# A change to a kernel

A Trainium2 kernel in raw Bass. Each change is traced through the code before it is run; then its result is given, and at the end why.

## The inputs

From the reference program:

~~~python
D_MODEL = 1024
BATCH = 1
SEQ = 512
DEPTH = 2
CHUNK = 64
HEAD_DIM = 64
NORM_EPS = 1e-6
D_RWKV = D_MODEL // 2
N_RWKV_HEADS = D_RWKV // HEAD_DIM
D_CONV = D_MODEL // 2
CONV_WIDTH = 31
LORA_DECAY = 64
LORA_ICLR = 64
LORA_GATE = 128
GN_EPS = 1e-5 * HEAD_DIM
CONV_LN_EPS = 1e-5
COLS_RWKV = 3 * D_RWKV + LORA_DECAY + LORA_ICLR + LORA_GATE
COLS_A = COLS_RWKV + 2 * D_CONV
N_FOX_HEADS = D_MODEL // HEAD_DIM
D_FOX = N_FOX_HEADS * HEAD_DIM
COLS_C = 4 * D_FOX + N_FOX_HEADS
Q_BLOCK = 128
D_FF = 2816
N_A_LAYERS = (DEPTH + 1) // 2
N_C_LAYERS = DEPTH // 2
GRID_W = 64
ROPE_THETA = 10000.0
EPS = 1e-6
MLA_HEADS = 6
MLA_NOPE = 64
MLA_ROPE = 32
MLA_V = 64
MLA_Q_RANK = 256
MLA_KV_RANK = 128
GQA_HEADS = 6
GQA_KV_HEADS = 2
GQA_DIM = 64
GMLP_GROUPS = 4
GMLP_DIM = 64
GMLP_CHUNK = 128
W_A = MLA_HEADS * MLA_V
W_B = GQA_HEADS * GQA_DIM
W_C = GMLP_GROUPS * GMLP_DIM
D_MIX = W_A + W_B + W_C
D_IN = 1568
MEM_TOKENS = 256
MEM_HEADS = 4
MEM_DIM = 128
CONV_W = 3
def setup_inputs(seed=0):
    out = dict(first_inputs(seed))
    for name, value in second_inputs(seed + 1).items():
        if name != "x":
            out[name + "_2"] = value
    return out
def setup_inputs(seed=0):
    import zlib
    import numpy as np
    out = dict(_drawn_inputs(seed))
    spreads = {}
    factors = {'a_lnx_g': 5.072,
     'c_q_norm_g': 7.198,
     'c_k_norm_g': 7.938,
     'mla_q_norm_2': 8.0,
     'gqa_q_norm_2': 8.0,
     'gqa_k_norm_2': 8.0,
     'gmlp_v_norm_2': 5.163,
     'gmlp_b_s_2': 5.412,
     'mem_x_norm_2': 8.0,
     'mem_kv_norm_2': 8.0,
     'ffn_conv_b_2': 8.0}
    for name, (base, spread) in spreads.items():
        noise = np.random.default_rng([zlib.crc32(name.encode()), seed]).standard_normal(out[name].shape)
        drawn = base * np.exp(spread * noise) if base else spread * noise
        out[name] = __import__('jax').numpy.asarray(drawn.astype(out[name].dtype))
    for name, factor in factors.items():
        out[name] = (out[name] * factor).astype(out[name].dtype)
    return out
~~~

## The kernel

This version passes the check below. Parts that the changes do not touch are left out, as marked.

~~~python
from contextlib import ExitStack
import numpy as np
import concourse.bass as bass
from concourse import mybir
ALU = mybir.AluOpType
ACT = mybir.ActivationFunctionType
AX = mybir.AxisListType
F32 = mybir.dt.float32
F32R = mybir.dt.float32r
P128 = 128
T = 512
TT = T // P128
D = 1024
DT = D // P128
# ... lines 15 to 17 left out
C = 32
NCH = T // C
NH = 8
NHP = NH // 2
CONVW = 31
MEM = 256
# ... lines 24 to 29 left out
            ("fb", 1), ("cqg", 1), ("ckg", 1),
            ("mixn", 16), ("memxn", 16), ("memkvn", 16), ("ffnn", 16), ("fin", 8),
            ("mqn", 4), ("mkvn", 2), ("vn", 4), ("on", 16),
            ("fcw", 2 * 3 * 2 * FT), ("fcb", 2 * 2 * FT)]
VEC_OFF = {}
NVEC = 0
for _n, _c in VEC_SPEC:
    VEC_OFF[_n] = NVEC
    NVEC += _c
CON_SPEC = [("ident", 128), ("ones", 128), ("blk", 128), ("causal", 128), ("mlow", C), ("mup", C),
            ("mupi", C), ("mupin", C), ("reset", T), ("cosa", TT * 16), ("sina", TT * 16),
            ("cosb", TT * 32), ("sinb", TT * 32)]
CON_OFF = {}
NCON = 0
for _n, _c in CON_SPEC:
    CON_OFF[_n] = NCON
    NCON += _c
ZC = 1312
ZP = ZC // 4
# ... lines 49 to 55 stand in the diff
PIECES = {k: sum(n * m for n, m in g) for k, g in GROUPS.items()}
def build(nc, dram, out, phases, final=True):
    ctx = ExitStack()
    with ctx:
        def sb(name, shape, dt=F32):
            t = ctx.enter_context(nc.sbuf_tensor(name, shape, dt))
            place[name] = nc.sbuf_base - 4 * int(np.prod(shape[1:]))
            return t
        place = {}
        def as_f32r(name, t, of):
            return nc.alloc_sbuf_tensor_at(name, list(t.shape), F32R, offset=place[of])
        X = sb("X", [128, DT, T])
        H = sb("H", [128, DT, T])
        SC = sb("SC", [128, DT, T])
        HID = sb("HID", [128, FT, T])
        RAW = sb("RAW", [128, 2, PIECE])
        WHI = sb("WHI", [128, 2, PIECE], F32R)
        WLO = sb("WLO", [128, 2, PIECE], F32R)
        WK = sb("WK", [128, 38, T])
        RS = sb("RS", [128, 2, T])
        VEC = sb("VEC", [128, NVEC])
        VH = sb("VH", [128, 96])
        OMU = sb("OMU", [128, 18])
# ... lines 79 to 81 left out
        PS = ctx.enter_context(nc.psum_tensor("PS", [128, 8, 512], F32))
        H_LO, HID_LO, WK_R = as_f32r("H_LO", H, "H"), as_f32r("HID_LO", HID, "HID"), as_f32r("WK_R", WK, "WK")
        XHI = 30
        sems = {}
        def S(name):
            if name not in sems:
                sems[name] = ctx.enter_context(nc.semaphore(name))
            return sems[name]
# ... lines 90 to 94 left out
        ident, ones, blk = con("ident"), con("ones"), con("blk")
        def flat(region, a, n):
            return region[:].rearrange("p u t -> p (u t)")[:, a * T:a * T + n]
        plan = []
        base = {"P": 0, "N": 0, "norm": 0, "made": 0, "post": 0, "unit": 0, "mix": 0, "hidden": 0}
        counts = {}
        for kind, idx in phases:
# ... lines 102 to 105 left out
            base["N"] += PIECES[kind]
            base["norm"] += 1
            base["made"] += kind not in LATE_ROOT
            base["post"] += kind in ("ffn", "mixa", "mixc")
            base["hidden"] += kind in ("ffn", "ffnc")
            base["mix"] += {"ffn": 0, "ffnc": 0, "mem": 4}.get(kind, DT)
            base["unit"] += {"mixc": 16 * TT, "mixb": 12 * TT, "mem": 4 * TT}.get(kind, 0)
        NP_, NT, NN = base["P"], base["N"], base["norm"]
        def wait_x(eng, pos, k):
# ... lines 115 to 118 left out
            if kind in ("ffn", "mixa", "mixc"):
                eng.wait_ge(S("x_post"), DT * b["post"] + k + 1)
            else:
                eng.wait_ge(S("panel_out"), b["P"] + PANELS[kind] - DT + k + 1)
        def group(b, kind, g):
            gs = GROUPS[kind]
            return (b["P"] + sum(n for n, _ in gs[:g]), b["N"] + sum(n * m for n, m in gs[:g]), *gs[g])
        def panels(eng, where, body, start=0, count=None):
# ... lines 127 to 132 left out
            if pairs > 1:
                with eng.Fori(0, pairs) as i:
                    for j in range(2):
                        P, N = P0 + e + j, N0 + (e + j) * per
                        body(Panel(P, N, i * 2 + (e + j), i * 2 + P, i * (2 * per) + N, i * per + N // 2))
# ... lines 138 to 141 left out
        def load_pieces(sp, where, src):
            def one(p):
                for s_ in range(where[3]):
                    if p.P0 >= 2 or p.N0 + s_ >= 2:
                        sp.wait_ge(S("w_lo"), p.N + (s_ - 1))
                    w = src(p.e, s_)
                    d = RAW[:, p.nslot(s_), 0:w.shape[-1]]
                    sp.dma_start(d, w).then_inc(S(f"raw_loaded{p.nslot(s_)}"), 16)
            panels(sp, where, one)
        def split_hi(act, slot, half, m):
            act.wait_ge(S(f"raw_loaded{slot}"), half * 16 + 16)
            if not isinstance(m, int) or m >= 2:
                act.wait_ge(S("piece_done"), m - 1)
            nc.scalar.activation(WHI[:, slot, :], RAW[:, slot, :], ACT.Copy).then_inc(S("w_hi"), 1)
        def split_lo(dve, slot, half, m):
            dve.wait_ge(S("w_hi"), m + 1)
            nc.vector.tensor_tensor(WLO[:, slot, :], RAW[:, slot, :], WHI[:, slot, :].bitcast(F32), ALU.subtract).then_inc(S("w_lo"), 1)
        def ahead(split, eng, p, s_):
            if isinstance(p.N, int) and p.N + s_ + 2 >= NT:
                return
            split(eng, p.nslot(s_), p.nhalf(s_) + 1, p.N + (s_ + 2))
        def pe_bank(pe, p):
            if p.P0 >= 2:
                pe.wait_ge(S("panel_out"), p.P - 1)
        def bank(slot, i=0):
            return PS[:, 4 * slot + i, :]
        def feature_hi(pe, p, s_, hi, ks, first, i=0, n=T, fresh=None):
            slot = p.nslot(s_)
            pe.wait_ge(S("w_lo"), p.N + (s_ + 1))
            for b_, k in enumerate(ks):
                w, o = slice(128 * b_, 128 * b_ + 128), PS[:, 4 * p.slot + i, 0:n]
                if fresh:
                    pe.wait_ge(S(fresh[0]), fresh[2] + k + 1)
                pe.matmul(o, WHI[:, slot, w], hi(k), start=(first and b_ == 0), stop=False)
                pe.matmul(o, WLO[:, slot, w], hi(k), start=False, stop=False)
        def feature_lo(pe, p, s_, lo, ks, last, i=0, n=T, fresh=None):
            for b_, k in enumerate(ks):
                w, o = slice(128 * b_, 128 * b_ + 128), PS[:, 4 * p.slot + i, 0:n]
                if fresh:
                    pe.wait_ge(S(fresh[1]), fresh[2] + k + 1)
                mm = pe.matmul(o, WHI[:, p.nslot(s_), w], lo(k), start=False, stop=(last and b_ == len(ks) - 1))
            mm.then_inc(S("piece_done"), 1)
        def feature_piece(pe, p, s_, hi, lo, ks, first, last, i=0, n=T, fresh=None):
            feature_hi(pe, p, s_, hi, ks, first, i, n, fresh)
# ... lines 186 to 196 left out
        def token_piece(pe, p, s_, hi, lo, ks, cols, first, last, tiles=TT, fresh=None):
            slot = p.nslot(s_)
            pe.wait_ge(S("w_lo"), p.N + (s_ + 1))
            for part in range(2):
                for t in range(tiles):
                    o = PS[:, 4 * p.slot + t, 0:cols]
                    for b_, k in enumerate(ks):
# ... lines 204 to 206 left out
                        if part == 0:
                            pe.matmul(o, hi(k, t), WHI[:, slot, w], start=(first and b_ == 0), stop=False)
                            pe.matmul(o, hi(k, t), WLO[:, slot, w], start=False, stop=False)
                        else:
                            mm = pe.matmul(o, lo(k, t), WHI[:, slot, w], start=False, stop=(last and b_ == len(ks) - 1))
            mm.then_inc(S("piece_done"), 1)
        def input_gain(kind, idx):
            if kind in ("ffn", "mixa", "mixc"):
                return lambda k: vec("ng", gain_row(kind, idx) + k)
            name = {"mixb": "mixn", "mem": "memxn", "ffnc": "ffnn"}[kind]
            return lambda k: vec(name, idx * DT + k)
        def gain_row(kind, idx):
            l = {"mixa": 0, "mixc": 1}.get(kind, idx // 2)
            return (l * 6 + (2 if kind != "ffn" else 4 * (idx % 2))) * DT
        def late(pos):
            return pos < len(plan) and plan[pos][0] in LATE_ROOT
# ... lines 223 to 232 left out
        def norm_add(pe, P0, k, first):
            mm = pe.matmul(bank(P0 % 2, 3), ones, SC[:, k, :], start=first, stop=(k == DT - 1))
            if k == DT - 1:
                mm.then_inc(S("norm_sum"), 1)
# ... lines 237 to 242 left out
        def early(pos):
            return pos > 0 and plan[pos - 1][0] in ("mixb", "mem", "ffnc")
        def norm_act(act, pos, n, P0, split=True):
# ... lines 246 to 248 left out
            if pos == 0:
                split_hi(act, 0, 0, 0)
                split_hi(act, 1, 0, 1)
            act.wait_ge(S("norm_sum"), n + 1)
            nc.scalar.activation(RS[:, 0, :], bank(P0 % 2, 3), ACT.Sqrt, bias=eps[:, 0:1], scale=1.0 / D).then_inc(S("norm_root"), 1)
# ... lines 254 to 273 left out
        def late_root_dve(dve, n, gain):
# ... lines 275 to 279 left out
            nc.vector.reciprocal(RS[:, 1, :], RS[:, 0, :]).then_inc(S("norm_recip"), 1)
            dve.wait_ge(S("norm_recip"), n + 1)
        def norm_dve(dve, n, gain, split=True):
            dve.wait_ge(S("norm_root"), n + 1)
            nc.vector.reciprocal(RS[:, 1, :], RS[:, 0, :]).then_inc(S("norm_recip"), 1)
            dve.wait_ge(S("norm_recip"), n + 1)
            for k in range(DT):
                nc.vector.scalar_tensor_tensor(out=H[:, k, :], in0=X[:, k, :], scalar=gain(k), in1=RS[:, 1, :],
# ... lines 288 to 303 left out
        def out_pieces(kind):
            nk = {"ffn": FT, "ffnc": FT, "mem": 4}.get(kind, DT)
# ... lines 306 to 309 left out
        def out_product(pe, kind, p, hi, lo, fresh):
            pe_bank(pe, p)
            ks = out_pieces(kind)
            for s_, k in enumerate(ks):
                feature_piece(pe, p, s_, hi, lo, k, s_ == 0, s_ == len(ks) - 1, fresh=fresh if p.is_first() else None)
        def out_done(eng, p, kind):
            eng.wait_ge(S("piece_done"), p.N + len(out_pieces(kind)))
        def post_pe(pe, kind, where, m, hi, lo, fresh):
            for d in range(DT):
                out_product(pe, kind, out_panel(where, d), hi, lo, fresh)
            pe.wait_ge(S("post_running"), (DT - 2) * (m + 1))
            pe.matmul(PS[:, 3, :], ones, SC[:, 0, :], start=True, stop=False)
            pe.wait_ge(S("post_squares"), DT * (m + 1))
            pe.matmul(PS[:, 3, :], ones, SC[:, DT - 1, :], start=False, stop=True).then_inc(S("post_sum"), 1)
# ... lines 324 to 327 left out
        def post_act(act, kind, where, m, pos):
            for d in range(DT):
                p = out_panel(where, d)
                for s_ in range(len(out_pieces(kind)) - 1):
                    ahead(split_hi, act, p, s_)
# ... lines 333 to 335 left out
                nc.scalar.activation(F[:, d, :], bank(p.slot), ACT.Copy).then_inc(S("panel_out"), 1)
                act.wait_ge(S("panel_out"), p.P + 1)
                nc.scalar.activation(SC[:, d, :], F[:, d, :], ACT.Square).then_inc(S("post_squares"), 1)
                ahead(split_hi, act, p, len(out_pieces(kind)) - 1)
            act.wait_ge(S("post_sum"), m + 1)
            nc.scalar.activation(RS[:, 0, :], PS[:, 3, :], ACT.Sqrt, bias=eps[:, 0:1], scale=1.0 / D).then_inc(S("post_root"), 1)
        def post_dve(dve, kind, where, m, gain):
            for d in range(DT):
                last = len(out_pieces(kind)) - 1
                for s_ in range(last):
                    ahead(split_lo, dve, out_panel(where, d), s_)
                running(dve, "post_running", (DT - 2) * m, "post_squares", DT * m, d - 1)
                ahead(split_lo, dve, out_panel(where, d), last)
            dve.wait_ge(S("post_root"), m + 1)
            nc.vector.reciprocal(RS[:, 1, :], RS[:, 0, :]).then_inc(S("post_recip"), 1)
            dve.wait_ge(S("post_recip"), m + 1)
            for k in range(DT):
                nc.vector.scalar_tensor_tensor(out=F[:, k, :], in0=F[:, k, :], scalar=gain(k), in1=RS[:, 1, :],
# ... lines 354 to 356 left out
        def res_pe(pe, kind, where, hi, lo, fresh):
            for d in range(DT):
                out_product(pe, kind, out_panel(where, d), hi, lo, fresh)
        def res_act(act, kind, where, after):
            last = len(out_pieces(kind)) - 1
            for d in range(DT):
                p = out_panel(where, d)
                for s_ in range(last):
                    ahead(split_hi, act, p, s_)
# ... lines 366 to 369 left out
                if d < DT - 1 or not after:
                    ahead(split_hi, act, p, last)
            if after:
                norm_square(act, after[0], DT - 1)
                ahead(split_hi, act, p, last)
        def res_dve(dve, kind, where, after):
            for d in range(DT):
                p, last = out_panel(where, d), len(out_pieces(kind)) - 1
                for s_ in range(last):
                    ahead(split_lo, dve, p, s_)
                out_done(dve, p, kind)
                nc.vector.tensor_tensor(X[:, d, :], X[:, d, :], bank(p.slot), ALU.add).then_inc(S("panel_out"), 1)
# ... lines 382 to 399 left out
        def ffn_act(act, n, b):
            def one(p):
                ahead(split_hi, act, p, 0)
                act.wait_ge(S("gate_scaled"), p.e + (FT * n + 1))
                gate = SC[:, p.slot, :]
                nc.scalar.activation(gate, gate, ACT.Silu).then_inc(S("silu_done"), 1)
                ahead(split_hi, act, p, 1)
                act.wait_ge(S("hidden_made"), p.e + (FT * b["hidden"] + 1))
                nc.scalar.activation(at_tile(WK_R, 8, p.e), at_tile(HID, 0, p.e), ACT.Copy).then_inc(S("hidden_hi"), 1)
            panels(act, group(b, "ffn", 0), one, 0, 2)
            panels(act, group(b, "ffn", 0), one, 2)
        def ffn_dve(dve, n, b):
            def one(p):
                gate, up = SC[:, p.slot, :], SC[:, 2 + p.slot, :]
                ahead(split_lo, dve, p, 0)
                dve.wait_ge(S("piece_done"), p.N + 1)
                nc.vector.tensor_tensor(gate, bank(p.slot), RS[:, 1, :], ALU.mult).then_inc(S("gate_scaled"), 1)
                ahead(split_lo, dve, p, 1)
                dve.wait_ge(S("piece_done"), p.N + 2)
                nc.vector.tensor_tensor(up, bank(p.slot, 1), RS[:, 1, :], ALU.mult).then_inc(S("panel_out"), 1)
                dve.wait_ge(S("panel_out"), p.P + 1)
                dve.wait_ge(S("silu_done"), p.e + (FT * n + 1))
                nc.vector.tensor_tensor(at_tile(HID, 0, p.e), gate, up, ALU.mult).then_inc(S("hidden_made"), 1)
                dve.wait_ge(S("hidden_hi"), p.e + (FT * b["hidden"] + 1))
                nc.vector.tensor_tensor(at_tile(HID_LO, 0, p.e), at_tile(HID, 0, p.e), at_tile(WK_R, 8, p.e).bitcast(F32),
                                        ALU.subtract).then_inc(S("hidden_lo"), 1)
# ... lines 426 to 435 left out
        env = dict(nc=nc, S=S, X=X, H=H, SC=SC, HID=HID, WK=WK, WK_R=WK_R, H_LO=H_LO, HID_LO=HID_LO, XHI=XHI, RS=RS, VEC=VEC, VH=VH, OMU=OMU,
# ... lines 437 to 439 left out
                   h_hi=h_hi, h_lo=h_lo, h_hi_t=h_hi_t, h_lo_t=h_lo_t, ahead=ahead, split_hi=split_hi, split_lo=split_lo,
# ... lines 441 to 450 left out
        def _(sp):
# ... lines 452 to 455 left out
            for pos, (kind, idx, n, b) in enumerate(plan):
                if kind == "ffn":
# ... lines 458 to 460 left out
            sp.wait_ge(S("norm_made") if final else S("panel_out"), DT * (base["made"] + 1) if final else NP_)
# ... lines 462 to 467 left out
        def _(pool):
            for i, v in enumerate((EPS, 1.0, GN_EPS, LN_EPS)):
                nc.gpsimd.memset(eps[:, i:i + 1], v).then_inc(S("eps_set"), 1)
            for pos, (kind, idx, n, b) in enumerate(plan):
                if not early(pos):
                    norm_pairs(pool, b["norm"])
                if kind != "ffn" and "pool" in mods[kind]:
# ... lines 475 to 478 left out
        def _(act):
            act.wait_ge(S("eps_set"), 4)
            act.wait_ge(S("vec_loaded"), 16)
            for pos, (kind, idx, n, b) in enumerate(plan):
                norm_act(act, pos, b["norm"], b["P"])
                if kind == "ffn":
# ... lines 485 to 496 left out
        def _(dve):
# ... lines 498 to 504 left out
            split_lo(dve, 0, 0, 0)
            split_lo(dve, 1, 0, 1)
            for pos, (kind, idx, n, b) in enumerate(plan):
# ... lines 508 to 510 left out
                if kind == "ffn":
# ... lines 512 to 522 left out
        def _(pe):
            pe.wait_ge(S("const_loaded"), 16)
            for pos, (kind, idx, n, b) in enumerate(plan):
                norm_pe(pe, pos, b["norm"], b["P"])
                where = group(b, kind, len(GROUPS[kind]) - 1)
                if kind == "ffn":
# ... lines 529 to 532 left out
                if kind == "ffnc":
# ... lines 534 to 536 left out
                hi, lo = lambda k: WK_R[:, hi0 + k, :], lambda k: H_LO[:, k, :]
                fresh = "mix_hi", "mix_lo", b["mix"]
                if kind in ("mixa", "mixc"):
                    post_pe(pe, kind, where, b["post"], hi, lo, fresh)
                else:
                    res_pe(pe, kind, where, hi, lo, fresh)
            if final:
                norm_pe(pe, len(plan), NN, NP_)
def at_tile(region, first, e):
    return region[:, first + e, :] if isinstance(e, int) else region[:, e + first, :]
class Panel:
    def __init__(self, P0, N0, e, P, N, half):
        self.P0, self.N0, self.e, self.P, self.N, self.half = P0, N0, e, P, N, half
        self.slot = P0 % 2
# ... lines 551 to 566 left out
def attention(env, spec):
    S, PS, AS, nc, ident = env["S"], env["PS"], env["AS"], env["nc"], env["ident"]
    units, scale = spec["units"], spec["scale"]
    N = len(units)
    def stat(i, U):
        return AS[:, i, U % 8:U % 8 + 1]
    def pe(pe, U0):
        def scores(u):
# ... lines 575 to 580 left out
            mm = pe.matmul(o, spec["q"](h, t), spec["k"](h, n), start=True, stop=extra is None)
            if extra:
                mm = pe.matmul(o, *extra(h, n), start=False, stop=True)
            mm.then_inc(S("at_scores"), 1)
        def turn(u):
# ... lines 586 to 590 left out
            for b in range(n // 128):
                mm = pe.transpose(PS[:, 3 + U % 2, 128 * b:128 * b + 128], spec["P"](U % 3)[:, 128 * b:128 * b + 128], ident)
            mm.then_inc(S("at_turned"), 1)
        def pv(u):
# ... lines 595 to 599 left out
            for b in range(nb):
                v = spec["v"](h, b)
                mm = pe.matmul(PS[:, 5 + U % 2, 0:spec["dv"]], spec["PT"](U % 3)[:, 128 * b:128 * b + 128], v,
                               start=(b == 0), stop=(b == nb - 1))
            mm.then_inc(S("at_pv"), 1)
        for u in range(N + 3):
            if u < N:
                scores(u)
            if 0 <= u - 2 < N:
                turn(u - 2)
            if 0 <= u - 3 < N:
                pv(u - 3)
    def act(act, U0):
        for u in range(N + 2):
            if u < N:
# ... lines 615 to 628 left out
    def dve(dve, U0):
        for u in range(N + 3):
            if u < N:
# ... lines 632 to 641 left out
            if 0 <= u - 3:
                h, t = units[u - 3]
                U = U0 + u - 3
# ... lines 645 to 649 left out
    return dict(pe=pe, act=act, dve=dve, n=N)
def turning(env, name, nf, src, rows=None, banks=(7, 3)):
    S, PS, ident = env["S"], env["PS"], env["ident"]
    rows = rows or (lambda f: 128)
    T_ = 4
    def pe(pe, at):
        for f in range(nf):
            if f >= 2:
                pe.wait_ge(S(name + "_placed"), at + f - 1)
            for t in range(T_):
                mm = pe.transpose(PS[0:rows(f), banks[f % 2], 128 * t:128 * t + 128], src(f, t), ident)
            mm.then_inc(S(name + "_turned"), 1)
# ... lines 662 to 666 left out
def make_ffnc(env):
    S, PS, HID, SC, H, vec, nc = (env[k] for k in ("S", "PS", "HID", "SC", "H", "vec", "nc"))
    bank, panels = env["bank"], env["panels"]
    STEPS = FT * 4
    def sp(sp, idx, n, b):
        env["load_pieces"](sp, env["group"](b, "ffnc", 0), lambda e, s_: env["dram"]["f_up"][idx, e, :, PIECE * s_:PIECE * s_ + PIECE])
        env["load_pieces"](sp, env["group"](b, "ffnc", 1),
                           lambda e, s_: env["dram"]["f_dn"][idx, e, :, PIECE * s_:min(PIECE * s_ + PIECE, FT * 128)])
    def pe(pe, idx, n, b):
        g, fresh, two_tiles = env["group"](b, "ffnc", 0), env["h_fresh"](b["norm"]), env["two_tiles"]
        panels(pe, g, lambda p: two_tiles(pe, p, fresh), 0, 1)
        panels(pe, g, lambda p: two_tiles(pe, p, None), 1)
    def ends_apart(eng, g, one):
        panels(eng, g, lambda p: one(p, first=True), 0, 1)
        panels(eng, g, one, 1, FT - 2)
        panels(eng, g, lambda p: one(p, last=True), FT - 1)
    def act(act, idx, n, b):
        WK_R = env["WK_R"]
        def one(p, first=False, last=False):
            e = p.e
            for part in range(2):
                if part == 1 or first:
                    env["ahead"](env["split_hi"], act, p, part)
                if part == 0:
                    act.wait_ge(S("cgate_scaled"), e + (FT * n + 1))
                else:
                    act.wait_ge(S("panel_out"), p.P + 1)
                nc.scalar.activation(SC[:, 4 * p.slot + part, :], SC[:, 4 * p.slot + 2 + part, :], ACT.Identity,
                                     bias=vec("fcb", idx * 2 * FT + part * FT + e),
                                     scale=vec("fcw", (idx * 3 + 1) * 2 * FT + part * FT + e)).then_inc(S("centre_tap"), 1)
            act.wait_ge(S("conv_step"), e * 4 + (STEPS * n + 2))
            nc.scalar.activation(SC[:, 4 * p.slot, :], SC[:, 4 * p.slot, :], ACT.Silu).then_inc(S("csilu_done"), 1)
            if not last:
                env["ahead"](env["split_hi"], act, p, 2)
            act.wait_ge(S("hidden_made"), e + (FT * b["hidden"] + 1))
            nc.scalar.activation(at_tile(WK_R, 8, e), at_tile(HID, 0, e), ACT.Copy).then_inc(S("hidden_hi"), 1)
        ends_apart(act, env["group"](b, "ffnc", 0), one)
    def dve(dve, idx, n, b):
        WK_R, HID_LO = env["WK_R"], env["HID_LO"]
        def one(p, first=False, last=False):
            e = p.e
            for part in range(2):
                if part == 1 or first:
                    env["ahead"](env["split_lo"], dve, p, part)
                y, z = SC[:, 4 * p.slot + part, :], SC[:, 4 * p.slot + 2 + part, :]
                dve.wait_ge(S("piece_done"), p.N + (part + 1))
                scaled = nc.vector.tensor_tensor(z, bank(p.slot, part), env["RS"][:, 1, :], ALU.mult)
                if part == 0:
                    scaled.then_inc(S("cgate_scaled"), 1)
                    dve.wait_ge(S("cgate_scaled"), e + (FT * n + 1))
                else:
                    scaled.then_inc(S("panel_out"), 1)
                    dve.wait_ge(S("panel_out"), p.P + 1)
                dve.wait_ge(S("centre_tap"), e * 2 + (2 * FT * n + part + 1))
                for i, tap in enumerate((0, 2)):
                    o, s = (y[:, 1:T], z[:, 0:T - 1]) if tap == 0 else (y[:, 0:T - 1], z[:, 1:T])
                    nc.vector.scalar_tensor_tensor(out=o, in0=s, scalar=vec("fcw", (idx * 3 + tap) * 2 * FT + part * FT + e),
                                                   in1=o, op0=ALU.mult, op1=ALU.add).then_inc(S("conv_step"), 1)
                    dve.wait_ge(S("conv_step"), e * 4 + (STEPS * n + 2 * part + i + 1))
            dve.wait_ge(S("csilu_done"), e + (FT * n + 1))
            nc.vector.tensor_tensor(at_tile(HID, 0, e), SC[:, 4 * p.slot, :], SC[:, 4 * p.slot + 1, :], ALU.mult).then_inc(S("hidden_made"), 1)
            if not last:
                env["ahead"](env["split_lo"], dve, p, 2)
            dve.wait_ge(S("hidden_hi"), e + (FT * b["hidden"] + 1))
            nc.vector.tensor_tensor(at_tile(HID_LO, 0, e), at_tile(HID, 0, e), at_tile(WK_R, 8, e).bitcast(F32),
                                    ALU.subtract).then_inc(S("hidden_lo"), 1)
        ends_apart(dve, env["group"](b, "ffnc", 0), one)
    return dict(sp=sp, pe=pe, act=act, dve=dve)
def make_mem(env):
    S, PS, SC, WK, H, vec, nc, flat = (env[k] for k in ("S", "PS", "SC", "WK", "H", "vec", "nc", "flat"))
    bank, ones, eps = env["bank"], env["ones"], env["eps"]
    NHM = 4
    raw = flat(WK, 0, DT * MEM).rearrange("p (k t) -> p k t", k=DT)
    sq = flat(SC, 0, DT * MEM).rearrange("p (k t) -> p k t", k=DT)
    root, recip = WK[:, 4, 0:MEM], WK[:, 5, 0:MEM]
    memn = flat(WK, 8, DT * MEM).rearrange("p (k t) -> p k t", k=DT)
    WK_R = env["WK_R"]
    memn_hi = flat(WK_R, 20, DT * MEM).rearrange("p (k t) -> p k t", k=DT)
    memn_lo = flat(WK_R, 8, DT * MEM).rearrange("p (k t) -> p k t", k=DT)
    HI0 = 0
    qT = WK[:, 12:16, :]
    kT = flat(WK, 16, NHM * MEM).rearrange("p (h t) -> p h t", h=NHM)
    V = flat(WK, 18, 2 * 512).rearrange("p (b v) -> p b v", b=2)
    O = flat(WK, 26, TT * 512).rearrange("p (t v) -> p t v", t=TT)
    def put(h, t, psum, recip_sum):
        return nc.vector.tensor_scalar(O[:, t, 128 * h:128 * h + 128], psum, recip_sum, None, ALU.mult)
    att = attention(env, dict(
        units=[(h, t) for h in range(NHM) for t in range(TT)], scale=lambda h: 128 ** -0.5, dv=128, keys=lambda t: MEM,
        q=lambda h, t: qT[:, h, 128 * t:128 * t + 128], k=lambda h, n: kT[:, h, :], v=lambda h, b: V[:, b, 128 * h:128 * h + 128],
        P=lambda i: WK[:, 20 + i, :], PT=lambda i: WK[:, 23 + i, :], put=put))
    turn_pe, turn_read = turning(env, "mem", NHM, lambda f, t: O[:, t, 128 * f:128 * f + 128])
    def sp(sp, idx, n, b):
        dram = env["dram"]
        load, group = env["load_pieces"], env["group"]
        load(sp, group(b, "mem", 0), lambda e, s_: dram["m_qk"][idx, e])
        load(sp, group(b, "mem", 1), lambda e, s_: dram["m_v"][idx, e, :, PIECE * s_:PIECE * s_ + PIECE])
        load(sp, group(b, "mem", 2), lambda e, s_: dram["m_o"][idx, e])
    def pool(pool, idx, n, b):
        pool.wait_ge(S("norm_squares"), DT * (b["norm"] + 1))
# ... lines 766 to 775 stand in the diff
        def q_one(p):
# ... lines 777 to 783 stand in the diff
            piece(pe, p, 0, lambda k: memn_hi[:, k, :], lambda k: memn_lo[:, k, :], range(DT), True, True, n=MEM)
        env["panels"](pe, qk, k_one, 4, 4)
        def v_one(p):
            env["pe_bank"](pe, p)
            for s_ in range(2):
                env["token_piece"](pe, p, s_, lambda k, t: memn_hi[:, k, 128 * t:128 * t + 128],
                                   lambda k, t: memn_lo[:, k, 128 * t:128 * t + 128], range(4 * s_, 4 * s_ + 4), 256, s_ == 0, s_ == 1, 2)
        env["panels"](pe, g_v, v_one)
        pe.wait_ge(S("panel_out"), P + 10)
        att["pe"](pe, b["unit"])
        pe.wait_ge(S("at_out"), b["unit"] + att["n"])
        turn_pe(pe, NHM * n)
    def act(act, idx, n, b):
        P = b["P"]
# ... lines 798 to 806 stand in the diff
        def copy(dst, n_):
            def one(p):
                ahead(hi, act, p, 0)
# ... lines 810 to 817 stand in the diff
            ahead(hi, act, p, 1)
            act.wait_ge(S("piece_done"), p.N + 2)
            nc.scalar.activation(V[:, :, 256 * p.e:256 * p.e + 256], PS[:, 4 * p.slot:4 * p.slot + 2, 0:256],
                                 ACT.Copy).then_inc(S("panel_out"), 1)
        env["panels"](act, g_v, v_one)
        att["act"](act, b["unit"])
# ... lines 824 to 829 stand in the diff
        for k in range(DT):
            nc.vector.scalar_tensor_tensor(out=memn[:, k, :], in0=raw[:, k, :], scalar=vec("memkvn", idx * DT + k),
                                           in1=recip, op0=ALU.mult, op1=ALU.mult).then_inc(S("mem_normed"), 1)
# ... lines 833 to 843 stand in the diff
def make_mixc(env):
    S, PS, SC, HID, WK, H, ST, vec, nc, flat = (env[k] for k in ("S", "PS", "SC", "HID", "WK", "H", "ST", "vec", "nc", "flat"))
    bank, eps, con = env["bank"], env["eps"], env["con"]
    NF = 16
    tok = lambda r, a: flat(r, a, TT * D).rearrange("p (t c) -> p t c", t=TT)
    q_tok, k_tok, v_tok, gate = tok(HID, 0), tok(HID, 8), tok(WK, 0), tok(WK, 8)
    qT, kT = WK[:, 16:24, :], WK[:, 24:32, :]
    sel = flat(HID, 16, NF * 128).rearrange("p (h c) -> p h c", h=NF)
    logf, cum, tmp = HID[:, 20, :], HID[:, 21, :], env["RS"][:, 0, :]
    HI0 = 16
    qg = ST[:, 2, 0:1]
    O = q_tok
    def put(h, t, psum, recip_sum):
        return nc.vector.scalar_tensor_tensor(out=O[:, t, HD * h:HD * h + HD], in0=psum, scalar=recip_sum,
                                              in1=gate[:, t, HD * h:HD * h + HD], op0=ALU.mult, op1=ALU.mult)
    def rows(h):
        return slice(HD * (h % 2), HD * (h % 2) + HD)
    att = attention(env, dict(
        units=[(h, t) for h in range(NF) for t in range(TT)], scale=lambda h: 1.0, dv=HD, keys=lambda t: 128 * (t + 1),
# ... lines 863 to 865 left out
        P=lambda i: WK[:, 32 + i, :], PT=lambda i: WK[:, 35 + i, :] if i < 2 else env["RS"][:, 1, :], put=put))
# ... lines 867 to 869 left out
        load, group, dram = env["load_pieces"], env["group"], env["dram"]
# ... lines 871 to 876 left out
    def pe(pe, idx, n, b):
        P = b["P"]
        fresh = env["h_fresh"](b["norm"])
        def one(p):
            env["pe_bank"](pe, p)
            for s_ in range(2):
                env["token_piece"](pe, p, s_, env["h_hi_t"], env["h_lo_t"], range(4 * s_, 4 * s_ + 4), 256, s_ == 0, s_ == 1,
                                   fresh=fresh if p.is_first() else None)
        g = env["group"](b, "mixc", 0)
        env["panels"](pe, g, one, 0, 1)
        env["panels"](pe, g, one, 1)
# ... lines 888 to 892 left out
        pe.wait_ge(S("panel_out"), P + 17)
# ... lines 894 to 900 left out
    def act(act, idx, n, b):
        P = b["P"]
        ahead, hi = env["ahead"], env["split_hi"]
        for i, (dst, fn) in enumerate(((q_tok, ACT.Copy), (k_tok, ACT.Copy), (v_tok, ACT.Copy), (gate, ACT.Sigmoid))):
            def one(p):
                ahead(hi, act, p, 0)
                ahead(hi, act, p, 1)
                act.wait_ge(S("piece_done"), p.N + 2)
                d = dst[:, :, bass.ds((p.e - 4 * i) * 256, 256)]
                nc.scalar.activation(d, PS[:, 4 * p.slot:4 * p.slot + 4, 0:256], fn).then_inc(S("panel_out"), 1)
            env["panels"](act, env["group"](b, "mixc", 0), one, 4 * i, 4)
            if i < 2:
                act.wait_ge(S("panel_out"), P + 4 * i + 4)
# ... lines 914 to 919 left out
        env["panels"](act, env["group"](b, "mixc", 1), lambda p: ahead(hi, act, p, 0))
        st = Steps(act, S("fox_act"))
        act.wait_ge(S("panel_out"), P + 17)
# ... lines 923 to 933 left out
    def dve(dve, idx, n, b):
# ... lines 935 to 937 left out
        def split(p):
            for s_ in range(2):
                env["ahead"](env["split_lo"], dve, p, s_)
# ... lines 941 to 954 left out
        env["panels"](dve, logits, lambda p: env["ahead"](env["split_lo"], dve, p, 0))
        dve.wait_ge(S("piece_done"), logits[1] + 1)
        nc.vector.tensor_scalar(logf, bank(logits[0] % 2), vec("fb", 0), None, ALU.add).then_inc(S("panel_out"), 1)
        dve.wait_ge(S("fox_act"), 3)
        dve.wait_ge(S("panel_out"), b["P"] + 17)
# ... lines 960 to 964 left out
def make_mixb(env):
    S, PS, SC, HID, WK, H, RS, vec, nc, flat = (env[k] for k in ("S", "PS", "SC", "HID", "WK", "H", "RS", "vec", "nc", "flat"))
    eps, con, ones = env["eps"], env["con"], env["ones"]
# ... lines 968 to 976 left out
    U = WK[:, 10:12, :]
# ... lines 978 to 989 left out
    mixed = [HID[:, 21, :], RS[:, 0, :]]
# ... lines 991 to 1002 left out
    att = attention(env, dict(
        units=[(h, t) for h in range(12) for t in range(TT)], scale=lambda h: (DQ if h < NQ else 64) ** -0.5, dv=64,
        keys=lambda t: T, q=q_of, k=k_of, v=v_of, P=lambda i: SC[:, i, :], PT=lambda i: SC[:, 3 + i, :], put=put))
# ... lines 1006 to 1014 left out
        load, group = env["load_pieces"], env["group"]
# ... lines 1016 to 1031 left out
    def pe(pe, idx, n, b):
        P = b["P"]
        fresh = env["h_fresh"](b["norm"])
        def one(p):
            env["pe_bank"](pe, p)
            for s_, ks in enumerate(ZK):
                env["token_piece"](pe, p, s_, env["h_hi_t"], env["h_lo_t"], ks, ZP, s_ == 0, s_ == 2,
                                   fresh=fresh if p.is_first() else None)
        g = env["group"](b, "mixb", 0)
        env["panels"](pe, g, one, 0, 1)
        env["panels"](pe, g, one, 1)
# ... lines 1043 to 1047 left out
        pe.wait_ge(S("panel_out"), P + 5)
# ... lines 1049 to 1052 left out
        for t in range(TT):
            for i in range(2):
                for k in range(2):
                    mm = pe.matmul(PS[:, 2 * t + i, 0:288], cqT[:, k, 128 * t:128 * t + 128], uq[:, k, 288 * i:288 * i + 288],
                                   start=(k == 0), stop=(k == 1))
        mm.then_inc(S("mla_up"), 1)
        pe.wait_ge(S("mla_copied"), 3 * n + 1)
        for t in range(TT):
            for i in range(2):
                mm = pe.matmul(PS[:, 2 * t + i, 0:384], ckvT[:, 128 * t:128 * t + 128], ukv[:, 384 * i:384 * i + 384],
                               start=True, stop=True)
        mm.then_inc(S("mla_up"), 1)
        pe.wait_ge(S("mla_copied"), 3 * n + 3)
        pe.wait_ge(S("vv_scaled"), n + 1)
        for gp in range(2):
            for t in range(TT):
                for g in (2 * gp, 2 * gp + 1):
                    mm = pe.matmul(PS[64 * (g % 2):64 * (g % 2) + 64, gp, 128 * t:128 * t + 128], vv[:, t, 64 * g:64 * g + 64],
                                   ws[:, g, :], start=True, stop=True)
        mm.then_inc(S("spatial"), 1)
        pe.wait_ge(S("hyb_dve"), STEPS * n + ROPED)
        turn_heads(pe, 16 * n)
        for k in range(2):
            pe.wait_ge(S("gmlp_squares"), 2 * n + k + 1)
            mm = pe.matmul(PS[:, 2, :], ones, SC[:, 6 + k, :], start=(k == 0), stop=(k == 1))
        mm.then_inc(S("gmlp_sum"), 1)
# ... lines 1079 to 1084 left out
    def act(act, idx, n, b):
        P = b["P"]
        ahead, hi = env["ahead"], env["split_hi"]
        def one(p):
            for s_ in range(3):
                ahead(hi, act, p, s_)
            act.wait_ge(S("piece_done"), p.N + 3)
            d = Z[:, :, bass.ds(p.e * ZP, ZP)]
            nc.scalar.activation(d, PS[:, 4 * p.slot:4 * p.slot + 4, 0:ZP], ACT.Copy).then_inc(S("panel_out"), 1)
        env["panels"](act, env["group"](b, "mixb", 0), one)
        u = env["group"](b, "mixb", 1)
        for s_ in range(2):
            env["panels"](act, u, lambda p: ahead(hi, act, p, s_))
        act.wait_ge(S("panel_out"), P + 4)
# ... lines 1099 to 1103 left out
        act.wait_ge(S("piece_done"), u[1] + 2)
        nc.scalar.activation(U, PS[:, 4 * s:4 * s + 2, :], ACT.Gelu_apprx_tanh).then_inc(S("panel_out"), 1)
# ... lines 1106 to 1128 left out
        nc.scalar.activation(RS[:, 0, :], PS[:, 2, :], ACT.Sqrt, bias=eps[:, 0:1], scale=1.0 / 256).then_inc(S("gmlp_root"), 1)
# ... lines 1130 to 1141 left out
    def dve(dve, idx, n, b):
        st = Steps(dve, S("hyb_dve"), STEPS * n)
        at0 = st.n
        for g, per in ((0, 3), (1, 2)):
            def split(p):
                for s_ in range(per):
                    env["ahead"](env["split_lo"], dve, p, s_)
# ... lines 1149 to 1212 left out
        nc.vector.reciprocal(RS[:, 1, :], RS[:, 0, :]).then_inc(S("gmlp_recip"), 1)
        dve.wait_ge(S("gmlp_recip"), n + 1)
        for gp in range(2):
            nc.vector.scalar_tensor_tensor(out=H[:, 6 + gp, :], in0=U[:, gp, :], scalar=vec("on", DT * idx + 6 + gp), in1=RS[:, 1, :],
                                           op0=ALU.mult, op1=ALU.mult).then_inc(S("gmlp_normed"), 1)
# ... lines 1218 to 1230 left out
def make_mixa(env):
    S, PS, SC, HID, WK, H, RS, vec, nc, flat = (env[k] for k in ("S", "PS", "SC", "HID", "WK", "H", "RS", "vec", "nc", "flat"))
    eps, con, ones, blk, bank, OMU = (env[k] for k in ("eps", "con", "ones", "blk", "bank", "OMU"))
# ... lines 1234 to 1260 left out
        load, group = env["load_pieces"], env["group"]
# ... lines 1262 to 1275 left out
    def pe(pe, idx, n, b):
        P = b["P"]
        fresh = env["h_fresh"](b["norm"])
        def one(p):
            env["pe_bank"](pe, p)
            env["feature_piece"](pe, p, 0, env["h_hi"], env["h_lo"], range(DT), True, True, fresh=fresh if p.is_first() else None)
# ... lines 1282 to 1284 left out
        pe.wait_ge(S("panel_out"), P + 22)
# ... lines 1286 to 1308 left out
        for kind, (l, r) in enumerate(((alpha, beta), (kappa, alpha), (kappa, rho), (beta, rho))):
# ... lines 1310 to 1313 left out
            for par in range(2):
                rows = slice(64 * par, 64 * par + 64)
                for q in range(TT):
                    for hp in range(NHP):
                        for j in range(4):
                            ts = slice(128 * q + C * j, 128 * q + C * j + C)
                            col = C * (4 * q + hp)
                            mm = pe.matmul(PS[C * j:C * j + C, 2 * kind + par, col:col + C], l[rows, hp, ts], r[rows, hp, ts],
                                           start=True, stop=True)
                mm.then_inc(S("mats_done"), 1)
# ... lines 1324 to 1335 left out
        for c in range(NCH):
# ... lines 1337 to 1339 left out
            for hp in range(NHP):
                mm = pe.matmul(PS[r, s, 128 * hp:128 * hp + 128], alpha[:, hp, ts], St[s][:, hp, :], start=False, stop=(hp == NHP - 1))
            mm.then_inc(S("rhs_done"), 1)
# ... lines 1343 to 1352 left out
            for h in range(NH):
                mm = pe.matmul(PS[r, 2 + s, 64 * h:64 * h + 64], Tt[r, hc(h, q), :], RS[r, 0, 64 * h:64 * h + 64], start=True, stop=True)
            mm.then_inc(S("u_done"), 1)
# ... lines 1356 to 1359 left out
            for hp in range(NHP):
                p = slice(128 * hp, 128 * hp + 128)
                mm = pe.matmul(PS[:, 4 + s, p], Bt[r, q, p], RS[r, 1, p], start=False, stop=(hp == NHP - 1))
            mm.then_inc(S("ds_done"), 1)
            for h in range(NH):
                mm = pe.matmul(PS[64 * (h % 2):64 * (h % 2) + 64, 6 + s, C * (h // 2):C * (h // 2) + C],
                               RS[r, 1, 64 * h:64 * h + 64], Qt[r, hc(h, q), :], start=False, stop=(h >= NH - 2))
            mm.then_inc(S("y_done"), 1)
# ... lines 1368 to 1374 left out
        for f in range(4):
            mm = pe.matmul(PS[:, 4, :], ones, acc[:, f, :], start=(f == 0), stop=(f == 3))
        mm.then_inc(S("ln_sum"), 1)
# ... lines 1378 to 1380 left out
        for f in range(4):
            pe.wait_ge(S("ln_squares"), f + 1)
            mm = pe.matmul(PS[:, 5, :], ones, csq[:, f, :], start=(f == 0), stop=(f == 3))
        mm.then_inc(S("ln_sum"), 1)
    def act(act, idx, n, b):
        P = b["P"]
        sc = nc.scalar
        ahead, hi, g = env["ahead"], env["split_hi"], env["group"](b, "mixa", 0)
        def shifted(p):
            ahead(hi, act, p, 0)
            act.wait_ge(S("piece_done"), p.N + 1)
            s = OMU[:, p.e:p.e + 1] if isinstance(p.e, int) else OMU[:, bass.ds(p.e, 1)]
            sc.activation(at_tile(HID, 0, p.e), bank(p.slot), ACT.Copy, scale=s).then_inc(S("shift_base"), 1)
        env["panels"](act, g, shifted, 0, 14)
        act.wait_ge(S("panel_out"), P + 14)
        for first, fn in ((14, ACT.Copy), (18, ACT.Sigmoid)):
            def plain(p):
                ahead(hi, act, p, 0)
                act.wait_ge(S("piece_done"), p.N + 1)
                sc.activation(at_tile(HID, 0, p.e), bank(p.slot), fn).then_inc(S("panel_out"), 1)
# ... lines 1401 to 1403 left out
        act.wait_ge(S("panel_out"), P + 22)
# ... lines 1405 to 1427 left out
        for c in range(NCH):
# ... lines 1429 to 1431 left out
            sc.activation(RS[r, 0, :], PS[r, s, :], ACT.Copy).then_inc(S("rhs_copied"), 1)
            act.wait_ge(S("u_done"), c + 1)
            sc.activation(RS[r, 1, :], PS[r, 2 + s, :], ACT.Copy).then_inc(S("u_copied"), 1)
# ... lines 1435 to 1447 left out
        sc.activation(RS[:, 0, :], PS[:, 5, :], ACT.Sqrt, bias=eps[:, 3:4], scale=1.0 / 512).then_inc(S("ln_root"), 1)
# ... lines 1449 to 1454 left out
    def dve(dve, idx, n, b):
        P = b["P"]
# ... lines 1457 to 1460 left out
        def shifted(p):
# ... lines 1462 to 1464 left out
            stt(out=o, in0=PS[:, 4 * p.slot, 0:T - 1], scalar=vec("mu", p.e), in1=o, op0=ALU.mult, op1=ALU.add).then_inc(S("panel_out"), 1)
        env["panels"](dve, g, shifted, 0, 14)
        env["panels"](dve, g, lambda p: env["ahead"](env["split_lo"], dve, p, 0), 14)
        dve.wait_ge(S("panel_out"), P + 22)
        dve.wait_ge(S("pads_set"), 1)
        for f in range(4):
            tt(glu[:, f, PAD:PAD + T], cval[:, f, :], cgate[:, f, :], ALU.mult).then_inc(S("glu_made"), 1)
# ... lines 1472 to 1558 left out
        for f in range(4):
            tt(acc[:, f, :], acc[:, f, :], RS[:, 1, :], ALU.mult).then_inc(S("ln_normed"), 1)
# ... lines 1561 to 1574 left out
    return dict(ffnc=make_ffnc, mem=make_mem, mixc=make_mixc, mixb=make_mixb, mixa=make_mixa)
# ... lines 1576 to 1677 left out
~~~

## The check

Each version is built for the chip and then run in the instruction-level simulator with its race detector on. The run must end, and the outputs must be finite and agree with the reference within bounds. A version can fail by a data race, a semaphore race, a deadlock, NaN or inf, wrong values, a read of memory that it has not written, or a refusal by the build. The simulator fills memory that was never written with NaN and refuses most reads of bytes that still belong to an earlier tile.

## Change 1, to the kernel above

~~~diff
--- before.py
+++ after.py
@@ -49,7 +49,7 @@
 PIECE = 8 * P128
 PHASES = [("ffn", 0), ("mixa", 0), ("ffn", 1), ("ffn", 2), ("mixc", 0), ("ffn", 3),
           ("mixb", 0), ("mem", 0), ("ffnc", 0), ("mixb", 1), ("mem", 1), ("ffnc", 1)]
-LATE_ROOT = ("ffn", "ffnc")
+LATE_ROOT = ("ffn", "ffnc", "mem")
 GROUPS = {"ffn": ((FT, 2), (DT, 3)), "mixa": ((22, 1), (DT, 1)), "mixc": ((16, 2), (1, 1), (DT, 1)),
           "mixb": ((4, 3), (1, 2), (DT, 1)), "mem": ((8, 1), (2, 2), (DT, 1)), "ffnc": ((FT, 2), (DT, 3))}
 PANELS = {k: sum(n for n, _ in g) for k, g in GROUPS.items()}
@@ -766,10 +766,6 @@
         pool.dma_start(raw, env["dram"]["m_mem"]).then_inc(S("mem_loaded"), 16)
     def pe(pe, idx, n, b):
         P = b["P"]
-        for k in range(DT):
-            pe.wait_ge(S("mem_squares"), DT * n + k + 1)
-            mm = pe.matmul(PS[:, 4 * ((P + 1) % 2) + 3, 0:MEM], ones, sq[:, k, :], start=(k == 0), stop=(k == DT - 1))
-        mm.then_inc(S("mem_sum"), 1)
         piece = env["feature_piece"]
         qk, g_v = env["group"](b, "mem", 0), env["group"](b, "mem", 1)
         fresh = env["h_fresh"](b["norm"])
@@ -777,7 +773,12 @@
             env["pe_bank"](pe, p)
             piece(pe, p, 0, env["h_hi"], env["h_lo"], range(DT), True, True, fresh=fresh if p.is_first() else None)
         env["panels"](pe, qk, q_one, 0, 1)
-        env["panels"](pe, qk, q_one, 1, 3)
+        env["panels"](pe, qk, q_one, 1, 1)
+        for k in range(DT):
+            pe.wait_ge(S("mem_squares"), DT * n + k + 1)
+            mm = pe.matmul(PS[:, 4 * ((P + 1) % 2) + 3, 0:MEM], ones, sq[:, k, :], start=(k == 0), stop=(k == DT - 1))
+        mm.then_inc(S("mem_sum"), 1)
+        env["panels"](pe, qk, q_one, 2, 2)
         pe.wait_ge(S("mem_lo"), DT * (n + 1))
         def k_one(p):
             env["pe_bank"](pe, p)
@@ -798,9 +799,10 @@
         act.wait_ge(S("mem_loaded"), 16 * (n + 1))
         for k in range(DT):
             nc.scalar.activation(sq[:, k, :], raw[:, k, :], ACT.Square).then_inc(S("mem_squares"), 1)
+        ahead, hi, qk = env["ahead"], env["split_hi"], env["group"](b, "mem", 0)
+        env["panels"](act, qk, lambda p: ahead(hi, act, p, 0), 0, 2)
         act.wait_ge(S("mem_sum"), n + 1)
         nc.scalar.activation(root, PS[:, 4 * ((P + 1) % 2) + 3, 0:MEM], ACT.Sqrt, bias=eps[:, 0:1], scale=1.0 / D).then_inc(S("mem_root"), 1)
-        ahead, hi = env["ahead"], env["split_hi"]
         for k in range(DT):
             act.wait_ge(S("mem_normed"), DT * n + k + 1)
             nc.scalar.activation(memn_hi[:, k, :], memn[:, k, :], ACT.Copy).then_inc(S("mem_hi"), 1)
@@ -810,8 +812,8 @@
                 act.wait_ge(S("piece_done"), p.N + 1)
                 nc.scalar.activation(dst(p.e), PS[:, 4 * p.slot, 0:n_], ACT.Copy).then_inc(S("panel_out"), 1)
             return one
-        qk, g_v = env["group"](b, "mem", 0), env["group"](b, "mem", 1)
-        env["panels"](act, qk, copy(lambda e: at_tile(WK, 12, e), T), 0, 4)
+        g_v = env["group"](b, "mem", 1)
+        env["panels"](act, qk, lambda p: ahead(hi, act, p, 0), 2, 2)
         env["panels"](act, qk, copy(lambda e: flat(WK, 16, NHM * MEM)[:, bass.ds((e - 4) * MEM, MEM)], MEM), 4, 4)
         def v_one(p):
             ahead(hi, act, p, 0)
@@ -824,6 +826,12 @@
         turn_read(act, NHM * n, lambda f, z: nc.scalar.activation(H[:, f, :], z, ACT.Copy))
         env["parts_act"](act, lambda act, k: act.wait_ge(S("mem_placed"), NHM * n + k + 1), b["mix"], NHM, HI0)
     def dve(dve, idx, n, b):
+        qk = env["group"](b, "mem", 0)
+        def q_one(p):
+            env["ahead"](env["split_lo"], dve, p, 0)
+            dve.wait_ge(S("piece_done"), p.N + 1)
+            nc.vector.tensor_tensor(at_tile(WK, 12, p.e), bank(p.slot), env["RS"][:, 1, :], ALU.mult).then_inc(S("panel_out"), 1)
+        env["panels"](dve, qk, q_one, 0, 2)
         dve.wait_ge(S("mem_root"), n + 1)
         nc.vector.reciprocal(recip, root).then_inc(S("mem_recip"), 1)
         dve.wait_ge(S("mem_recip"), n + 1)
@@ -833,11 +841,12 @@
         for k in range(DT):
             dve.wait_ge(S("mem_hi"), DT * n + k + 1)
             nc.vector.tensor_tensor(memn_lo[:, k, :], memn[:, k, :], memn_hi[:, k, :].bitcast(F32), ALU.subtract).then_inc(S("mem_lo"), 1)
-        for g in range(2):
-            def one(p):
-                for s_ in range(g + 1):
-                    env["ahead"](env["split_lo"], dve, p, s_)
-            env["panels"](dve, env["group"](b, "mem", g), one)
+        env["panels"](dve, qk, q_one, 2, 2)
+        env["panels"](dve, qk, lambda p: env["ahead"](env["split_lo"], dve, p, 0), 4, 4)
+        def v_one(p):
+            for s_ in range(2):
+                env["ahead"](env["split_lo"], dve, p, s_)
+        env["panels"](dve, env["group"](b, "mem", 1), v_one)
         att["dve"](dve, b["unit"])
         env["parts_dve"](dve, b["mix"], NHM, HI0)
     return dict(sp=sp, pool=pool, pe=pe, act=act, dve=dve, hi0=HI0)
~~~

### Trace

**Step 1. Hunks.**
- LATE_ROOT gains "mem". This alters `late(pos)`, `base["made"]`, and the H and RS handling for mem norms.
- `pe`: the eight mem-sum matmuls (bank 4*((P+1)%2)+3, `mem_squares`, `mem_sum`) move behind q panels 0 and 1. Panels 2 and 3 follow them.
- `act`: the `split_hi` look-ahead for q0 and q1 now sits before the `mem_sum` wait.
- `act`: the q copies into WK[12..15], with their `piece_done` waits and `panel_out` increments, are gone. Only `ahead` stays for q2 and q3.
- `dve`: `q_one` for panels 0 and 1 comes first. It reads `bank(p.slot)` and RS[:,1,:], writes WK[12+e] and increments `panel_out`.
- `dve`: q2 and q3 come after the `mem_lo` loop, followed by the look-aheads for k and v.

**Step 2. Late root and the counters.** `base["made"] += kind not in LATE_ROOT` drops mem, and the final wait uses `DT * (base["made"] + 1)`. Whether the late path leaves `norm_made` alone lies in omitted lines. The reciprocal into RS[:,1,:] in `late_root_dve` is followed by `dve.wait_ge(S("norm_recip"), n + 1)`, so a later DVE read of RS by `q_one` is ordered, provided the main loop calls it for mem. That call is not printed; ffn and ffnc rely on the same `late` test. Scaling each q column by the token's reciprocal root is algebraically right, because RS varies along the token axis, which is the free axis of the q tile.

**Step 3. Operands of `q_one`.** The multiply takes one PSUM input, one SBUF input and an SBUF output, all F32. The Trainium skill's PSUM page allows VectorE one tensor input from PSUM, so it is legal. The destinations are WK[12..15]. Neighbours are raw WK[0..3], root and recip WK[4] and WK[5], memn and memn_lo WK[8..11], kT WK[16..17], V WK[18..19], memn_hi WK[20..23], and the h hi half from XHI = 30 onward. None overlaps WK[12..15].

**Step 4. Does the moved mem sum deadlock or share a bank?** Let N0 be the first mem piece and P the first panel. PE q0 needs `w_lo` N0+1, and q1 needs N0+2. Both are made by look-aheads of the previous phase. ACT writes all eight squares before its q look-aheads, so the `mem_squares` waits are met. ACT's `ahead` for q0 splits piece 2 and waits `piece_done` N0+1. For q1 it splits piece 3 and waits N0+2. PE delivers both before or without `mem_sum`. PE then sums and ACT takes the root. DVE q0 waits `w_hi` N0+3 and q1 waits N0+4, both supplied by those ACT splits. PE q2 needs `w_lo` N0+3 and `panel_out` P+1; PE q3 needs N0+4 and P+2. All are met, so no cycle appears here. The sum's bank is 3 or 7 on the slot opposite P, the norm sum uses `bank(P0 % 2, 3)`, and q0 and q1 use banks 0 and 4. They are disjoint.

**Step 5. SC reuse.** `sq` covers SC[0..3]. ACT writes it after `norm_act`, where `act.wait_ge(S("norm_sum"), n + 1)` precedes the root. The norm matmuls reading SC have finished by then, so this one closes.

**Step 6. Middle of the phase.** DVE waits `mem_root`, makes recip, memn and mem_lo, with ACT making mem_hi between. ACT then does `ahead` for q2 (piece 4, waits `piece_done` N0+3) and q3 (piece 5, waits N0+4). PE has issued q2 and q3 without needing `mem_lo`. DVE q2 splits piece 4 and brings `panel_out` to P+3. DVE q3 splits piece 5, waits `piece_done` N0+4, multiplies, and increments.

**Step 7. Who owns each `panel_out` increment?** Formerly ACT did q0..q3, k4..k7 and v8..v9, all on one queue. Now DVE does q0..q3 and ACT does k and v. The question is whether ACT's k4 increment can precede DVE's q3 increment.
- PE k4 waits `mem_lo` DT*(n+1), which DVE meets before q2. It also waits `panel_out` P+3 (q0, q1, q2) and `w_lo` N0+5, the split of piece 4, which DVE does in q2. Nothing there needs q3.
- ACT k4 runs `ahead`, splitting piece 6. That takes `raw_loaded`, whose load waited `w_lo` N0+5, plus `piece_done` N0+5. Next comes `act.wait_ge(S("piece_done"), p.N + 1)`, again N0+5. It then copies and increments `panel_out`. No wait there names q3 either.
- On DVE, q3's multiply comes after the split of piece 5, and nobody in the chain to k4 waits even for that split.

So q3 and k4 increment one semaphore from two engines with no order between them.

**Step 8. Which wait depends on it?** PE k5 has slot parity equal to q3's. `pe.wait_ge(S("panel_out"), p.P - 1)` is P+4 and should mean that q0..q3 have left. It can be met by q0, q1, q2 and k4. Its other wait, `w_lo` N0+6, is the split of piece 5, which precedes q3's multiply on the DVE queue and so does not cover it. PE k5 may then start writing q3's bank while DVE reads it. The typical timing favours q3: DVE has one split and one multiply to do, while k4 needs 24 matmuls, an ACT split and a copy. That is duration, not an ordering.

**Step 9. Does a line close it elsewhere?** In `mixa` the same handover from DVE to ACT has `act.wait_ge(S("panel_out"), P + 14)` between the DVE panels and the ACT panels. In mem's `act`, the look-ahead over panels 2 and 3 is followed directly by `copy(...)` over 4,4. No such wait is printed, and the span is fully shown. The finding stands, on both mem layers.

**Step 10. Later places.** PE's `panel_out` P+10 wait before attention requires all ten increments, so qT is complete by then. The v panels use the ACT queue after k. The output panels come from `res_dve` and need PE products issued after P+10. These hold. The look-ahead counts on DVE are four q, four k and two per v, matching ACT.

**Step 11. Weighing.** Arithmetic, operands and liveness look sound. The fault is the unowned order of the q3 and k4 increments. In the likely simulated timing q3 lands first, so the data would probably be right and the bank free. The ambiguous increments on `panel_out`, which PE's P+4 wait can be met by, should be reported as a semaphore race. A reported bank data race on q3's PSUM bank is the second possibility.

Verdict before the run: it fails with a semaphore race (chance of passing: 8 in 100).

### Result

The version failed with a semaphore race.

~~~text
SemaphoreRace: PE (I-19510) waits for semaphore $134 panel_out >= 192, which can be met by DVE (I-8991) (incremented it to 192) and also by Activation (I-4141) (incremented it to 193): on hardware the wait may pass after either.
~~~

## Trying a fix

Steps 7 and 8 found this fault. Earlier phases give P = 188, so PE waits for `panel_out` P + 4 = 192 before k5. DVE's 192 is q3; Activation's 193 is k4. ACT must wait P + 4 before the k copies, ordering k4's increment after q3's.

~~~diff
--- before.py
+++ after.py
@@ -815,4 +815,5 @@
         g_v = env["group"](b, "mem", 1)
         env["panels"](act, qk, lambda p: ahead(hi, act, p, 0), 2, 2)
+        act.wait_ge(S("panel_out"), P + 4)
         env["panels"](act, qk, copy(lambda e: flat(WK, 16, NHM * MEM)[:, bass.ds((e - 4) * MEM, MEM)], MEM), 4, 4)
         def v_one(p):
~~~

ACT can add to `panel_out` only after q3 has brought it to P + 4, so k5's wait needs all four q panels. No cycle arises: DVE q3 needs `w_hi` for piece 5, split before the new wait, and `piece_done` N0+4, for which PE needs `w_lo` N0+4 and `panel_out` P+2. The return to DVE in `res_dve` is ordered by PE's P+10 wait. The remaining risk is the late-root path for mem in left-out lines, which a first fault may have hidden. Chance of passing: 88 in 100.

The patched version passed the check.

The pass confirms that the added wait clears the semaphore race and brings no deadlock, also with mem on the late-root path; the patched version was not run on a chip. It cures the fault, because ACT's first `panel_out` increment now follows DVE's fourth. What it gives up is some overlap: ACT's look-ahead and copy for panel 4 can no longer run before DVE's multiply of panel 3. No other change to the kernel was needed to pass.

## Why change 1 failed

The deciding rule behind the message: an increment that a wait does not count, but that can meet it in place of one that it counts, must be ordered after that wait or after the increments that the wait counts. Panel 4's increment was ordered after neither k5's wait nor panel 3's increment. The code shows the missing order. Before the change all ten increments of the q, k and v panels came from ACT, so its queue alone kept them in order.

A chip could meet this fault. Panels 3 and 5 share a bank, and PE could write it while DVE still reads. The Trainium skill's PSUM page says that such a meeting raises `PSUM_COLLISION` and returns wrong data. No chip was run.

The trace in hindsight. Steps 7 and 8 decided it and hold: no wait on the way to panel 4's increment names panel 3's, and this opens the wait for P+4.

The message lists DVE's increment first, as steps 8 and 11 expected of the simulated timing. Step 2 rested on left-out lines for the late root; the patched version keeps that path and passes. The bank race that step 11 named as second possibility was not reported. It has the same cause, and the patched version does not have it, since P+4 now implies that panel 3 has been read. "On both mem layers" is supported by the shared code, but the message shows only one wait.

To carry over. When part of a run of increments on one counting semaphore moves to another engine, look at each consumer wait that counts increments of the engine that comes first in the run but not the first increment of the engine that follows it. That first increment must be ordered after the increments that the wait counts, or after the wait itself. One wait of the engine that follows for the last increment of the engine that comes first, as in the patch, settles all of these consumer waits at once.
